# A change to a kernel

A Trainium2 kernel in raw Bass. Each change is traced through the code before it is run; then its result is given, and at the end why.

## The inputs

From the reference program:

~~~python
D_MODEL = 1024
BATCH = 1
SEQ = 256
DEPTH = 2
HEAD_DIM = 64
SB_HEADS = D_MODEL // 256
SB_WIDTH = SB_HEADS * HEAD_DIM
CV_WIDTH = D_MODEL // 4
CV_KERNEL = 31
DL_HEADS = D_MODEL // 128
DL_WIDTH = DL_HEADS * HEAD_DIM
MIX_WIDTH = SB_WIDTH + CV_WIDTH + DL_WIDTH
IN_WIDTH = 3 * SB_WIDTH + 2 * CV_WIDTH + 3 * DL_WIDTH
DL_PATTERN = ((128, 1), (512, 4), (2048, 16))
BLOCK = 128
ROPE_THETA = 10000.0
N_MEM = 256
X_HEADS = 4
X_HEAD_DIM = D_MODEL // X_HEADS
D_FF = 2816
FFN_KERNEL = 3
EPS = 1e-6
kernel_name = 'hybrid_stickbreak_conformer_dilated'
_drawn_inputs = setup_inputs
def setup_inputs(seed: int = 0) -> dict:
    key = jax.random.key(seed)
    ks = jax.random.split(key, 32)
    f32 = jnp.float32
    def dense(k, shape, fan_in):
        return jax.random.normal(k, shape, f32) * (fan_in ** -0.5)
    def gain(k, shape):
        return 1.0 + 0.02 * jax.random.normal(k, shape, f32)
    def bias(k, shape):
        return 0.02 * jax.random.normal(k, shape, f32)
    offset = jax.random.randint(ks[2], (BATCH, 1), 0, 1024, dtype=jnp.int32)
    positions = (offset + jnp.arange(SEQ, dtype=jnp.int32)[None, :]).astype(jnp.int32)
    return {
        'x': jax.random.normal(ks[0], (BATCH, SEQ, D_MODEL), f32),
        'mem': jax.random.normal(ks[1], (BATCH, N_MEM, D_MODEL), f32),
        'positions': positions,
        'mix_norm_pre': gain(ks[3], (DEPTH, D_MODEL)),
        'w_in': dense(ks[4], (DEPTH, D_MODEL, IN_WIDTH), D_MODEL),
        'cv_w': dense(ks[5], (DEPTH, CV_KERNEL, CV_WIDTH), CV_KERNEL),
        'cv_b': bias(ks[6], (DEPTH, CV_WIDTH)),
        'cv_ln_g': gain(ks[7], (DEPTH, CV_WIDTH)),
        'cv_ln_b': bias(ks[8], (DEPTH, CV_WIDTH)),
        'cv_pw_w': dense(ks[9], (DEPTH, CV_WIDTH, CV_WIDTH), CV_WIDTH),
        'cv_pw_b': bias(ks[10], (DEPTH, CV_WIDTH)),
        'w_out': dense(ks[11], (DEPTH, MIX_WIDTH, D_MODEL), MIX_WIDTH),
        'mix_norm_post': gain(ks[12], (DEPTH, D_MODEL)),
        'x_norm_pre': gain(ks[13], (DEPTH, D_MODEL)),
        'mem_norm': gain(ks[14], (DEPTH, D_MODEL)),
        'x_wq': dense(ks[15], (DEPTH, D_MODEL, D_MODEL), D_MODEL),
        'x_wk': dense(ks[16], (DEPTH, D_MODEL, D_MODEL), D_MODEL),
        'x_wv': dense(ks[17], (DEPTH, D_MODEL, D_MODEL), D_MODEL),
        'x_wo': dense(ks[18], (DEPTH, D_MODEL, D_MODEL), D_MODEL),
        'x_norm_post': gain(ks[19], (DEPTH, D_MODEL)),
        'ffn_norm_pre': gain(ks[20], (DEPTH, D_MODEL)),
        'ffn_w_up': dense(ks[21], (DEPTH, D_MODEL, 2 * D_FF), D_MODEL),
        'ffn_conv_w': dense(ks[22], (DEPTH, FFN_KERNEL, 2 * D_FF), FFN_KERNEL),
        'ffn_conv_b': bias(ks[23], (DEPTH, 2 * D_FF)),
        'ffn_w_down': dense(ks[24], (DEPTH, D_FF, D_MODEL), D_FF),
        'ffn_norm_post': gain(ks[25], (DEPTH, D_MODEL)),
    }
def setup_inputs(seed=0):
    import zlib
    import numpy as np
    out = dict(_drawn_inputs(seed))
    spreads = {}
    factors = {'cv_ln_g': 3.689,
     'cv_ln_b': 4.655,
     'mix_norm_post': 2.884,
     'x_norm_pre': 3.329,
     'x_norm_post': 3.29,
     'ffn_norm_pre': 2.988,
     'ffn_conv_b': 2.858,
     'ffn_norm_post': 4.114,
     'cv_pw_b': 2.975}
    for name, (base, spread) in spreads.items():
        noise = np.random.default_rng([zlib.crc32(name.encode()), seed]).standard_normal(out[name].shape)
        drawn = base * np.exp(spread * noise) if base else spread * noise
        out[name] = jnp.asarray(drawn.astype(out[name].dtype))
    for name, factor in factors.items():
        out[name] = (out[name] * factor).astype(out[name].dtype)
    return out
~~~

## The kernel

This version passes the check below. Parts that the changes do not touch are left out, as marked.

~~~python
from contextlib import ExitStack
import numpy as np
import concourse.bass as bass
from concourse import mybir
F32 = mybir.dt.float32
F32R = mybir.dt.float32r
BF16 = mybir.dt.bfloat16
I32 = mybir.dt.int32
ACT = mybir.ActivationFunctionType
ALU = mybir.AluOpType
AX_X = mybir.AxisListType.X
P = 128
DEPTH = 2
D = 1024
SEQ = 256
TOK = SEQ // P
KC = D // P
HD = 64
SB_W, CV_W, DL_W = 256, 256, 512
DL_HEADS = DL_W // HD
CV_K = 31
D_FF = 2816
# ... lines 23 to 25 left out
NT = 512
HALF = HD // 2
UNITS = 2
GW = UNITS * NT
PER_TILE = KC // UNITS
UP_TILES = 2 * D_FF // NT
# ... lines 32 to 40 left out
G_XO = G_XQ + 2 * PER_TILE
G_UP = G_XO + 2 * PER_TILE
G_DOWN = G_UP + UP_TILES * PER_TILE
GROUPS = G_DOWN + 2 * DOWN_GROUPS
RING = 4
AHEAD = RING - 1
HELD = 4
def held(g):
    return G_XO <= g < G_XO + HELD or G_UP <= g < G_UP + HELD
def load_order(g):
    u = g % GROUPS - G_UP
    return g if not 0 <= u < 2 * HELD else g + (HELD if u < HELD else -HELD)
def used_before(g):
    return g + 1 - (RING + HELD if G_XO <= g < G_UP + 2 * HELD + RING else RING)
# ... lines 55 to 75 left out
        self.engine, self.sem, self.n = engine, sem, 0
# ... lines 77 to 83 left out
    def __init__(self, sem, per_layer, before=0, unit=1):
        self.sem, self.per_layer, self.before, self.unit = sem, per_layer, before, unit
    def at(self, layer, n):
        return (layer * self.per_layer + (self.before + n)) * self.unit
def hybrid_trunk(nc, x, mem, pos, consts, gains, params, pw, stream, out):
    with ExitStack() as ctx:
        def sb(name, cols, dt=F32):
            return ctx.enter_context(nc.sbuf_tensor(name, [P, cols], dt))
        def signal(name, per_layer, before=0, unit=1):
            return Signal(ctx.enter_context(nc.semaphore(name)), per_layer, before, unit)
# ... lines 94 to 96 left out
        arena = sb("arena", ARENA)
        gT = nc.alloc_sbuf_tensor_at("gT", [P, 2 * FFC * SEQ], F32R, offset=base)
        assert 2 * g_bytes <= ARENA * 4
        gT_tile = lambda j, part: gT[:, (2 * j + part) * 2 * SEQ:(2 * j + part + 1) * 2 * SEQ]
        held_at = 14 * 1024
        held_hi = nc.alloc_sbuf_tensor_at("held_hi", [P, HELD * GW], F32R, offset=base + held_at)
        held_lo = nc.alloc_sbuf_tensor_at("held_lo", [P, HELD * GW], F32R, offset=base + held_at + HELD * GW * 4)
        assert held_at + 2 * HELD * GW * 4 <= ARENA * 4
        raw = sb("raw", RING * GW)
        whi = sb("whi", RING * GW, F32R)
# ... lines 107 to 114 stand in the diff
        mT_lo = sb("mT_lo", KC * SEQ, F32R)
        memn = sb("memn", TOK * D)
        KT = sb("KT", KC * SEQ)
        V = sb("V", TOK * D)
        gpre = sb("gpre", D)
        gpost = sb("gpost", D)
        par = sb("par", PC)
        pww = sb("pww", 2 * CV_W)
        cst = sb("cst", CC)
        trig = sb("trig", TOK * 2 * HALF)
        stat = sb("stat", 96)
        posi = sb("posi", TOK, I32)
        junk = sb("junk", TOK * D, BF16)
# ... lines 128 to 138 left out
        qr, kr = sb_a[:, 0:TOK * NT], sb_a[:, TOK * NT:2 * TOK * NT]
        ra, rb = sb_a[:, 2 * TOK * NT:2 * TOK * NT + NT], sb_a[:, 2 * TOK * NT + NT:2 * TOK * NT + 2 * NT]
        dqT = part(4 * SEQ).rearrange("p (c n) -> p c n", c=4)
        dkT = part(4 * SEQ).rearrange("p (c n) -> p c n", c=4)
        dlv = part(TOK * NT)
# ... lines 144 to 146 left out
        sms = [[sm0[:, 0:AW], sm0[:, AW:2 * AW]], [V[:, NT:NT + AW], V[:, D + NT:D + NT + AW]]]
        pT = part(2 * AW).rearrange("p (h n) -> p h n", h=2)
        sb_w = [a.rearrange("p c n -> p (c n)")[:, 0:2 * AW] for a in (dqT, dkT)]
        rows = [xn[:, 0:TOK * NT], xn[:, TOK * NT:2 * TOK * NT]]
        taken[0] = 0
        qT = part(KC * SEQ).rearrange("p (c n) -> p c n", c=KC)
        xp = part(2 * TOK * SEQ).rearrange("p (b t n) -> p b t n", b=2, t=TOK)
        xpT = part(2 * SEQ)
        assert taken[0] * 4 <= held_at
        def home(g):
            hi, lo = (held_hi, held_lo) if held(g) else (whi, wlo)
            s = slice(g % RING * GW, (g % RING + 1) * GW)
# ... lines 159 to 174 stand in the diff
        tri = cst[:, CC_TRI:CC_TRI + P]
        ones = cst[:, CC_ONE:CC_ONE + P]
        sbmask = cst[:, CC_SB:CC_SB + 2 * AW]
        negm = cst[:, CC_NEG:CC_NEG + AW]
        mult = cst[:, CC_MUL:CC_MUL + AW]
        raw_in = [signal(f"raw_in{s}", GROUPS // RING, unit=16) for s in range(RING)]
        w_hi = signal("w_hi", GROUPS)
        w_lo = signal("w_lo", GROUPS)
        w_used = signal("w_used", GROUPS, before=RING)
# ... lines 184 to 253 left out
        mix_hi = signal("mix_hi", KC)
        mix_lo = signal("mix_lo", KC)
        rows_in = signal("rows_in", 3 * TOK)
        rows_tr = signal("rows_tr", TOK)
        qT_in = signal("qT_in", 2 + TOK)
        q_half = signal("q_half", 1)
        xs_done = signal("xs_done", X_HEADS)
        xnb = signal("xnb", X_HEADS)
        xe_done = signal("xe_done", X_HEADS)
        xp_ready = signal("xp_ready", X_HEADS)
        xp_tr = signal("xp_tr", X_HEADS)
        xpT_in = signal("xpT_in", X_HEADS)
        xo_done = signal("xo_done", X_HEADS)
# ... lines 267 to 272 stand in the diff
        gv_done = signal("gv_done", UP_TILES)
        g_hi = signal("g_hi", UP_TILES)
        g_lo = signal("g_lo", UP_TILES)
        half_set = signal("half_set", 0, before=1)
        dve_chain = ctx.enter_context(nc.semaphore("dve_chain"))
        act_chain = ctx.enter_context(nc.semaphore("act_chain"))
        out_done = signal("out_done", 0, before=TOK, unit=16)
        def st(i, n=1):
# ... lines 281 to 285 left out
        def chunks(buf, b, t):
            return buf[:, :].rearrange("p (c n) -> p c n", c=KC)[:, 4 * b:4 * b + 4, t * P:(t + 1) * P]
        def blocks(ps, n=4):
            return ps[:, 0:n * P].rearrange("p (c n) -> p c n", c=n)
        block = ctx.enter_context(nc.Block())
        @block.sync
        def _(sp_):
            tiles = lambda a: a.rearrange("(t p) n -> p t n", p=P)
            sp_.dma_start(cst[:, 0:CC_TRI], consts[:, 0:CC_TRI]).then_inc(head_in.sem, 16)
            sp_.dma_start(memn[:, 0:D], mem[0:P, :]).then_inc(mem0_in.sem, 16)
            sp_.dma_start(gpre[:, :], gains[0, MEM_G, :].partition_broadcast(P)).then_inc(mgain_in.sem, 16)
            sp_.dma_start(memn[:, D:2 * D], mem[P:2 * P, :]).then_inc(mem1_in.sem, 16)
            for s in range(2):
                sp_.dma_start(raw[:, s * GW:(s + 1) * GW], stream[s]).then_inc(raw_in[s].sem, 16)
            sp_.dma_start(h[:, :].rearrange("p (t n) -> p t n", t=TOK), tiles(x)).then_inc(x_in.sem, 16)
            for s in range(2, RING):
                sp_.dma_start(raw[:, s * GW:(s + 1) * GW], stream[s]).then_inc(raw_in[s].sem, 16)
            sp_.dma_start(cst[:, CC_TRI:CC], consts[:, CC_TRI:CC]).then_inc(cst_in.sem, 16)
            for g in range(RING, DEPTH * GROUPS):
                s = g % RING
                sp_.wait_ge(w_lo.sem, g + 1 - RING)
                sp_.dma_start(raw[:, s * GW:(s + 1) * GW], stream[load_order(g)]).then_inc(raw_in[s].sem, 16)
            for t in range(TOK):
                sp_.wait_ge(h_ready.sem, h_ready.at(DEPTH, 2 * (t + 1) - 2 * TOK))
                sp_.dma_start(out[t * P:(t + 1) * P, :], h[:, t * D:(t + 1) * D]).then_inc(out_done.sem, 16)
# ... lines 311 to 367 left out
        def _(act):
            own = Chain(act, act_chain)
            def memory_hi(l, t, n0=0):
                for b in range(2):
                    act.wait_ge(mt_tr.sem, mt_tr.at(l, n0 + 2 * t + b + 1))
                    act.activation(chunks(mT_hi, b, t), blocks(psCD[b]), ACT.Copy).then_inc(mt_hi.sem, 1)
            def split_group(l, g):
                s = g % RING
                act.wait_ge(raw_in[s].sem, raw_in[s].at(l, g // RING + 1))
                act.wait_ge(w_used.sem, w_used.at(l, used_before(g)))
                act.activation(home(g)[0], raw[:, s * GW:(s + 1) * GW], ACT.Copy).then_inc(w_hi.sem, 1)
# ... lines 379 to 398 left out
            for l in range(DEPTH):
                split_to = [RING]
                def split(upto):
                    upto = min(upto, GROUPS * (DEPTH - l) - 1)
                    for g in range(split_to[0], upto + 1):
                        split_group(l, g)
                    split_to[0] = max(split_to[0], upto + 1)
# ... lines 406 to 408 left out
                def squares_first(bank_set, g_end):
                    act.wait_ge(w_used.sem, w_used.at(l, g_end))
                    for t in range(TOK):
                        square_y(t, 0, bank_set)
                def turn(i, halves, g_end):
# ... lines 414 to 421 left out
                    for n, bank_set, _, g in halves:
                        act.wait_ge(w_used.sem, w_used.at(l, g))
# ... lines 424 to 431 left out
                def turn_to_up():
# ... lines 433 to 438 left out
                    act.wait_ge(w_used.sem, w_used.at(l, G_XO + 6))
# ... lines 440 to 442 left out
                    act.wait_ge(w_used.sem, w_used.at(l, G_XO + 2 * PER_TILE))
# ... lines 444 to 448 left out
                def input_hi(i, t):
                    for b in range(2):
                        act.wait_ge(xt_tr.sem, xt_tr.at(l, 2 * TOK * i + 2 * t + b + 1))
                        act.activation(chunks(xT_hi, b, t), blocks(psCD[b]), ACT.Copy).then_inc(xt_hi.sem, 1)
                def transposed_in(dst, src, g_end, arrived):
                    act.wait_ge(w_used.sem, w_used.at(l, g_end))
                    for b in range(2):
                        act.activation(dst[:, b * 2 * SEQ:(b + 1) * 2 * SEQ], src[b], ACT.Copy).then_inc(arrived.sem, 1)
                def v_rows(n, src, g_end):
                    act.wait_ge(w_used.sem, w_used.at(l, g_end))
                    for t in range(TOK):
                        act.activation(V[:, t * D + n * NT:t * D + (n + 1) * NT], src[t], ACT.Copy).then_inc(V_in.sem, 1)
# ... lines 461 to 475 left out
                def p_columns(c):
                    for r in range(2):
# ... lines 478 to 480 left out
                        act.activation(pT[:, r, :], psCD[r][:, 0:AW], ACT.Copy).then_inc(pT_in.sem, 1)
# ... lines 482 to 504 left out
                act.wait_ge(w_used.sem, w_used.at(l, G_CV + PER_TILE))
                def columns(dst, ready, arrived):
                    for t in range(TOK):
                        act.wait_ge(ready.sem, ready.at(l, t + 1))
                        act.activation(dst[:, :, t * P:(t + 1) * P], blocks(psCD[t]), ACT.Copy).then_inc(arrived.sem, 1)
                act.activation(sig, accs[1][1][:, :], ACT.Sigmoid).then_inc(cv_sig.sem, 1)
# ... lines 511 to 519 left out
                act.wait_ge(w_used.sem, w_used.at(l, G_DLV + PER_TILE))
                for t in range(TOK):
                    act.activation(dlv[:, t * NT:(t + 1) * NT], accs[1][t][:, :], ACT.Copy).then_inc(dlv_in.sem, 1)
# ... lines 523 to 544 left out
                act.wait_ge(w_used.sem, w_used.at(l, G_SBV + PER_TILE // 2))
                act.activation(sbv, accs[1][0][:, :], ACT.Copy).then_inc(sbv_in.sem, 1)
# ... lines 547 to 558 left out
                mixed_hi(1, sbo_done, 2, psAB[1][:, 0:SEQ])
                for c in range(2):
                    act.wait_ge(ln_tb.sem, ln_tb.at(l, c + 1))
                    act.activation(sil[:, c * SEQ:(c + 1) * SEQ], psCD[c][:, 0:SEQ], ACT.Silu,
                                   scale=par[:, PC_LNG + c:PC_LNG + c + 1],
                                   bias=par[:, PC_LNB + c:PC_LNB + c + 1]).then_inc(silu.sem, 1)
                v_rows(0, [accs[1][t][:, :] for t in range(TOK)], G_WV0 + PER_TILE)
                split(G_OUT + AHEAD)
                for c in range(2):
                    mixed_hi(2 + c, pw_done, c + 1, psCD[c][:, 0:SEQ], par[:, PC_PWB + c:PC_PWB + c + 1])
# ... lines 569 to 573 left out
                v_rows(1, psAB, G_WV1 + PER_TILE)
                split(G_XQ + PER_TILE - 1)
                input_hi(1, 1)
                def rows_out(bank_set, dst, g_end):
                    act.wait_ge(w_used.sem, w_used.at(l, g_end))
                    for t in range(TOK):
                        act.activation(dst[:, t * NT:(t + 1) * NT], accs[bank_set][t][:, :], ACT.Copy).then_inc(rows_in.sem, 1)
                def exp_head(hd):
# ... lines 582 to 584 left out
                    for t in range(TOK):
                        e = act.activation(xp[:, hd % 2, t, :], psAB[hd % 2][:, t * SEQ:(t + 1) * SEQ], ACT.Exp,
                                           bias=st(S_XNB + 2 * (hd % 2) + t), scale=(D // X_HEADS) ** -0.5,
                                           accum_out=st(S_XDEN + 2 * (hd % 2) + t))
                    e.then_inc(xe_done.sem, 1)
                def xp_columns(hd):
# ... lines 591 to 593 left out
                    act.activation(xpT, psCD[0][:, :], ACT.Copy).then_inc(xpT_in.sem, 1)
                def crossed_hi(hd):
                    act.wait_ge(xo_done.sem, xo_done.at(l, hd + 1))
                    act.activation(oT_hi[:, hd * 2 * SEQ:(hd + 1) * 2 * SEQ], psCD[1][:, :], ACT.Copy).then_inc(xo_hi.sem, 1)
# ... lines 598 to 600 left out
                for t in range(TOK):
                    act.wait_ge(rows_tr.sem, rows_tr.at(l, t + 1))
                    act.activation(qT[:, 0:4, t * P:(t + 1) * P], blocks(psCD[t]), ACT.Copy).then_inc(qT_in.sem, 1)
# ... lines 604 to 607 left out
                for b, (done, n) in enumerate(((q_half, 1), (w_used, G_XQ + 2 * PER_TILE))):
                    act.wait_ge(done.sem, done.at(l, n))
                    act.activation(qT[:, 4 + 2 * b:6 + 2 * b, :].rearrange("p c n -> p (c n)"), accs[1][b][:, :],
                                   ACT.Copy).then_inc(qT_in.sem, 1)
# ... lines 612 to 622 left out
                split(G_XO + 4 + AHEAD)
                crossed_hi(3)
                turn_to_up()
                split(G_UP + 2 * HELD + 2)
                rows_out(1, rows[0], G_UP + HELD)
                split(G_UP + 2 * HELD + 3)
                rows_out(0, rows[1], G_UP + 2 * HELD)
# ... lines 630 to 636 stand in the diff
                        act.wait_ge(gv_done.sem, gv_done.at(l, j - 1))
                    for c in range(4):
                        fc = (FFC if c >= 2 else 0) + 2 * j + c % 2
                        e = act.activation(y[:, c, :], up_chunk(j, c), ACT.Identity,
# ... lines 641 to 646 stand in the diff
                        act.wait_ge(g_lo.sem, g_lo.at(l, j - 1))
                    act.activation(ffg[j % 2].rearrange("p (c n) -> p c n", c=2), ffy[j % 2][:, 0:2, :],
                                   ACT.Gelu_apprx_tanh).then_inc(gelu_done.sem, 1)
                def gate_hi(j):
                    act.wait_ge(gv_done.sem, gv_done.at(l, j + 1))
                    act.activation(gT_tile(j, 0), ffg[j % 2], ACT.Copy).then_inc(g_hi.sem, 1)
                gate(0)
                split(G_UP + 3 * PER_TILE)
                gate(1)
                gelu(0)
                split(G_UP + 3 * PER_TILE + 1)
                gate_hi(0)
                gelu(1)
                split(G_UP + 3 * PER_TILE + 2)
# ... lines 661 to 666 stand in the diff
                    gate_hi(j)
                if not ends(l, 2):
                    split(G_DOWN + 7 + AHEAD)
                    memory_hi(l, 0)
                    split(G_DOWN + 9 + AHEAD)
                    memory_hi(l, 1)
                split(G_DOWN + DOWN_GROUPS - 1 + AHEAD)
# ... lines 674 to 677 left out
        def _(dve):
            own = Chain(dve, dve_chain)
            tiny = lambda c: st(c, TOK)
            def split_group(l, g):
                s = g % RING
                cols = slice(s * GW, (s + 1) * GW)
                dve.wait_ge(w_hi.sem, w_hi.at(l, g + 1))
                hi, lo = home(g)
                dve.tensor_tensor(lo, raw[:, cols], hi.bitcast(F32), ALU.subtract).then_inc(w_lo.sem, 1)
            def mean_square(out_col, sq_col):
                return dve.tensor_scalar(st(out_col), st(sq_col), 1.0 / D, EPS, ALU.mult, ALU.add)
# ... lines 689 to 699 left out
            for t in range(TOK):
                for k in range(2):
                    cols = slice((2 * t + k) * HALF, (2 * t + k + 1) * HALF)
                    e = dve.tensor_scalar(turns_[:, cols], ang[:, cols], float(1 / (2 * np.pi)), 0.25 if k == 0 else 0.0,
                                          ALU.mult, ALU.add)
            own.link(e)
            nearest = 1.5 * 2.0 ** 23
            own.link(dve.tensor_scalar(turns_, turns_, nearest, -nearest, ALU.add, ALU.add))
# ... lines 708 to 712 left out
            for c in (part1, part2, part3):
                own.link(dve.scalar_tensor_tensor(ang, turns_, -c, ang, ALU.mult, ALU.add))
            for t in range(TOK):
                cols = slice(2 * t * HALF, (2 * t + 1) * HALF)
                e = dve.tensor_scalar(ang[:, cols], ang[:, cols], float(np.pi / 2), None, ALU.add)
# ... lines 718 to 721 left out
            for t in range(TOK):
                rows = slice(t * D, (t + 1) * D)
# ... lines 724 to 729 left out
            def memory_gain():
                for t in range(TOK):
                    dve.tensor_tensor(xn[:, t * D:(t + 1) * D], memn[:, t * D:(t + 1) * D], gpre[:, :],
                                      ALU.mult).then_inc(mg_done.sem, 1)
            def memory_lo(l, t, n0=0):
                for b in range(2):
                    dve.wait_ge(mt_hi.sem, mt_hi.at(l, n0 + 2 * t + b + 1))
                    dve.tensor_tensor(chunks(mT_lo, b, t), blocks(psCD[b]), chunks(mT_hi, b, t).bitcast(F32),
# ... lines 738 to 749 left out
            def norm_input(l, i, t):
                dve.wait_ge(h_sq.sem, h_sq.at(l, 2 * TOK * i + 2 * (t + 1)))
                own.link(dve.tensor_scalar(st(S_H0 + t), st(S_HSQ + 2 * t), 1.0 / D, EPS, ALU.mult, ALU.add))
                dve.scalar_tensor_tensor(st(S_HMS + t), st(S_HSQ + 2 * t + 1), 1.0 / D, st(S_H0 + t),
                                         ALU.mult, ALU.add).then_inc(h_ms.sem, 1)
            def norm_scale(l, i, t, n_gain):
                dve.wait_ge(gpre_in.sem, gpre_in.at(l, n_gain))
                dve.wait_ge(h_rs.sem, h_rs.at(l, TOK * i + t + 1))
                for n in range(2):
                    cols = slice(t * D + n * NT, t * D + (n + 1) * NT)
                    dve.scalar_tensor_tensor(xn[:, cols], h[:, cols], st(S_HRS + t),
                                             gpre[:, n * NT:(n + 1) * NT], ALU.mult, ALU.mult).then_inc(xn_ready.sem, 1)
# ... lines 762 to 766 left out
            for l in range(DEPTH):
                split_to = [RING]
                def split(upto):
                    upto = min(upto, GROUPS * (DEPTH - l) - 1)
                    for g in range(split_to[0], upto + 1):
                        split_group(l, g)
                    split_to[0] = max(split_to[0], upto + 1)
                def input_lo(i, t):
                    for b in range(2):
                        dve.wait_ge(xt_hi.sem, xt_hi.at(l, 2 * TOK * i + 2 * t + b + 1))
                        dve.tensor_tensor(chunks(xT_lo, b, t), blocks(psCD[b]),
                                          chunks(xT_hi, b, t).bitcast(F32), ALU.subtract).then_inc(xt_lo.sem, 1)
# ... lines 779 to 783 left out
                def output_first(i, bank_set, g_end, n_gain):
                    dve.wait_ge(w_used.sem, w_used.at(l, g_end))
# ... lines 786 to 791 left out
                def turn(i, halves, g_end):
                    def output_rest(t):
                        for n, bank_set, counts in halves:
                            dve.wait_ge(y_sq.sem, y_sq.at(l, counts[t]))
                            if n:
                                dve.scalar_tensor_tensor(st(S_YMS + t), st(S_YSQ + 2 * t + 1), 1.0 / D,
                                                         st(S_Y0 + t), ALU.mult, ALU.add).then_inc(y_ms.sem, 1)
# ... lines 799 to 826 left out
                def turn_to_up():
                    def second(t):
                        dve.wait_ge(y_sq.sem, y_sq.at(l, 2 * TOK + 2 * t + 2))
                        dve.scalar_tensor_tensor(st(S_YMS + t), st(S_YSQ + 2 * t + 1), 1.0 / D,
                                                 st(S_Y0 + t), ALU.mult, ALU.add).then_inc(y_ms.sem, 1)
                        output_gain(t, 1, 1)
                    def first(t):
# ... lines 834 to 853 left out
                def add_output(i, t):
                    dve.wait_ge(y_rs.sem, y_rs.at(l, TOK * i + t + 1))
                    for n in range(2):
                        cols = slice(t * D + n * NT, t * D + (n + 1) * NT)
                        dve.scalar_tensor_tensor(h[:, cols], xn[:, cols], st(S_YRS + t), h[:, cols],
                                                 ALU.mult, ALU.add).then_inc(h_ready.sem, 1)
                def rope(bank_set, dst, g_end, roped):
                    dve.wait_ge(w_used.sem, w_used.at(l, g_end))
                    for t in range(TOK):
# ... lines 863 to 877 left out
                        dve.tensor_tensor(d4[:, :, 1], a4[:, :, 1], b4[:, :, 0], ALU.add).then_inc(roped.sem, 1)
# ... lines 879 to 910 left out
                def conv_taps(lo, hi):
                    for j in range(lo, hi):
                        for c in range(2):
                            w = par[:, PC_CVW + c * CV_K + j:PC_CVW + c * CV_K + j + 1]
                            src, acc = gpad[:, c, j:j + SEQ], cacc[:, c * SEQ:(c + 1) * SEQ]
# ... lines 916 to 925 left out
                def sb_masked(c):
                    dve.wait_ge(z_done.sem, z_done.at(l, c + 1))
                    view = lambda a: a.rearrange("p (h n) -> p h n", h=2)
                    dve.scalar_tensor_tensor(view(zs), psA[:, :, 0:AW], HD ** -0.5, view(sbmask),
                                             ALU.mult, ALU.add).then_inc(zs_ready.sem, 1)
                def sb_keep(c):
                    dve.wait_ge(sp0_ready.sem, sp0_ready.at(l, c + 1))
                    dve.scalar_tensor_tensor(sp, zs, 0.0, sp, ALU.max, ALU.add).then_inc(sp_ready.sem, 1)
                def sb_between(c):
# ... lines 935 to 938 left out
                    dve.tensor_tensor(view(tt), psA[:, :, 0:AW], view(zs), ALU.add).then_inc(t_ready.sem, 1)
# ... lines 940 to 1006 left out
                mixed_lo(5, 0, accs[0][0][:, 0:SEQ])
                sb_between(1)
                for t in range(TOK):
                    dve.wait_ge(ln_tr.sem, ln_tr.at(l, t + 1))
                    own.link(dve.bn_stats(st(S_BN + 6 * t, 6), psCD[t][:, 0:CV_W]))
                    own.link(dve.bn_aggr(st(S_MV + 2 * t, 2), st(S_BN + 6 * t, 6)))
                    dve.tensor_scalar(st(S_LMS + t), st(S_MV + 2 * t + 1), EPS, None, ALU.add).then_inc(ln_ms.sem, 1)
                for t in range(TOK):
                    dve.wait_ge(ln_rs.sem, ln_rs.at(l, t + 1))
                    dve.tensor_scalar(lnn[:, t * CV_W:(t + 1) * CV_W], psCD[t][:, 0:CV_W], st(S_MV + 2 * t),
                                      st(S_LRS + t), ALU.subtract, ALU.mult).then_inc(ln_n.sem, 1)
                split(G_WV0 + 3 + AHEAD)
                mixed_lo(6, 1, psAB[1][:, 0:SEQ])
                split(G_OUT + AHEAD)
                for c in range(2):
                    mixed_lo(7 + c, 2 + c, psCD[c][:, 0:SEQ], par[:, PC_PWB + c:PC_PWB + c + 1])
# ... lines 1023 to 1028 left out
                def cross_max(hd):
                    dve.wait_ge(xs_done.sem, xs_done.at(l, hd + 1))
                    b = hd % 2
                    own.link(dve.tensor_reduce(st(S_XMX + 2 * b, 2),
                                               psAB[b][:, :].rearrange("p (t n) -> p t n", t=TOK), AX_X, ALU.max))
                    dve.tensor_scalar(st(S_XNB + 2 * b, 2), st(S_XMX + 2 * b, 2), -(D // X_HEADS) ** -0.5, None,
# ... lines 1035 to 1042 left out
                def crossed_lo(hd):
                    dve.wait_ge(xo_hi.sem, xo_hi.at(l, hd + 1))
                    cols = slice(hd * 2 * SEQ, (hd + 1) * 2 * SEQ)
                    dve.tensor_tensor(oT_lo[:, cols], psCD[1][:, :], oT_hi[:, cols].bitcast(F32),
# ... lines 1047 to 1055 left out
                crossed_lo(0)
                cross_max(3)
                cross_norm(3)
                split(G_XO + AHEAD)
                crossed_lo(1)
                split(G_XO + 2 + AHEAD)
                crossed_lo(2)
                split(G_XO + 4 + AHEAD)
# ... lines 1064 to 1069 stand in the diff
                    for k in range(2):
                        for c in range(4):
                            fc = (FFC if c >= 2 else 0) + 2 * j + c % 2
                            u = up_chunk(j, c)
                            shift = k + 1
                            if k and c == 0:
                                dve.wait_ge(own.sem, own.n)
                            e = dve.scalar_tensor_tensor(y[:, c, shift:SEQ], u[:, 0:SEQ - shift],
                                                         par[:, PC_FW + 3 * fc + 1 - k:PC_FW + 3 * fc + 2 - k],
                                                         y[:, c, shift:SEQ], ALU.mult, ALU.add)
# ... lines 1080 to 1082 left out
                    e.then_inc(y_conv.sem, 1)
# ... lines 1084 to 1091 left out
                split(G_UP + 2 * HELD + 3)
                up_taps(0)
                split(G_UP + 3 * PER_TILE)
                gated(0)
                split(G_UP + 3 * PER_TILE + 1)
                up_taps(1)
                gated_lo(0)
                gated(1)
                split(G_UP + 3 * PER_TILE + 2)
# ... lines 1101 to 1106 stand in the diff
                    gated_lo(j)
                if not ends(l, 2):
                    split(G_DOWN + 6 + AHEAD)
                    dve.wait_ge(gpre_in.sem, gpre_in.at(l, 3))
                    memory_gain()
                    split(G_DOWN + 7 + AHEAD)
                    memory_lo(l, 0)
                    split(G_DOWN + 9 + AHEAD)
# ... lines 1115 to 1120 left out
        def _(pe):
            pe.nop().then_inc(w_used.sem, RING)
            pe.wait_ge(head_in.sem, 16)
            def flip(dst, src, n=4):
                for i in range(n):
                    e = pe.transpose(dst[:, i * P:(i + 1) * P], src[:, i * P:(i + 1) * P], ident)
                return e
            def memory(l, t):
                pe.wait_ge(mg_done.sem, mg_done.at(l, t + 1))
                for b in range(2):
                    pe.wait_ge(mt_lo.sem, mt_lo.at(l, 2 * t + b - 1))
                    flip(psCD[b], xn[:, t * D + b * NT:t * D + (b + 1) * NT]).then_inc(mt_tr.sem, 1)
            for t in range(TOK):
                pe.wait_ge(mg_done.sem, mg_done.at(0, t - TOK + 1))
                for b in range(2):
                    if t:
                        pe.wait_ge(mt_lo.sem, mt_lo.at(0, b + 1 - 2 * TOK))
                    flip(psCD[b], xn[:, t * D + b * NT:t * D + (b + 1) * NT]).then_inc(mt_tr.sem, 1)
            pe.wait_ge(mt_lo.sem, mt_lo.at(0, 0))
            for l in range(DEPTH):
                def product(g0, groups, lhs, outs, k0=0, k_of=KC, width=NT, order=None):
                    hi, lo = lhs
                    per = GW // width
                    for g in range(g0, g0 + groups):
                        s = g % RING
                        pe.wait_ge(w_lo.sem, w_lo.at(l, g + 1))
                        for u in range(per):
                            k = k0 + (g - g0) * per + u
                            c = k if order is None else order[k]
                            cols = slice(s * GW + u * width, s * GW + (u + 1) * width)
                            for t in range(TOK):
                                a_hi = hi[:, c * SEQ + t * P:c * SEQ + (t + 1) * P]
                                a_lo = lo[:, c * SEQ + t * P:c * SEQ + (t + 1) * P]
                                pe.matmul(outs[t], a_hi, whi[:, cols], start=k == 0, stop=False)
                                pe.matmul(outs[t], a_hi, wlo[:, cols], start=False, stop=False)
                                e = pe.matmul(outs[t], a_lo, whi[:, cols], start=False, stop=k == k_of - 1)
                        e.then_inc(w_used.sem, 1)
                def transposed_product(g0, groups, rhs, outs, k0=0, k_of=KC):
                    hi, lo = rhs
                    for g in range(g0, g0 + groups):
                        s = g % RING
                        pe.wait_ge(w_lo.sem, w_lo.at(l, g + 1))
                        for u in range(UNITS):
                            k = k0 + (g - g0) * UNITS + u
                            toks = slice(k * SEQ, (k + 1) * SEQ)
                            for c in range(4):
                                cols = slice(s * GW + u * NT + c * P, s * GW + u * NT + (c + 1) * P)
                                dst = feature_chunk(outs, c)[:, 0:SEQ]
                                pe.matmul(dst, whi[:, cols], hi[:, toks], start=k == 0 and c % 2 == 0, stop=False)
# ... lines 1170 to 1175 stand in the diff
                def first_product(i, g0, lhs, outs):
                    hi, lo = lhs
                    for t in range(TOK):
                        for g in range(g0, g0 + PER_TILE):
                            s = g % RING
                            if t == 0:
                                pe.wait_ge(w_lo.sem, w_lo.at(l, g + 1))
                                if g == g0 + PER_TILE - 1:
                                    inputs(i, 1)
                            if (g - g0) * UNITS % 4 == 0:
                                pe.wait_ge(xt_lo.sem, xt_lo.at(l, 2 * TOK * i + 2 * t + (g - g0) * UNITS // 4 + 1))
                            for u in range(UNITS):
                                k = (g - g0) * UNITS + u
                                cols = slice(s * GW + u * NT, s * GW + (u + 1) * NT)
                                a_hi = hi[:, k * SEQ + t * P:k * SEQ + (t + 1) * P]
                                a_lo = lo[:, k * SEQ + t * P:k * SEQ + (t + 1) * P]
                                pe.matmul(outs[t], a_hi, whi[:, cols], start=k == 0, stop=False)
                                pe.matmul(outs[t], a_hi, wlo[:, cols], start=False, stop=False)
                                e = pe.matmul(outs[t], a_lo, whi[:, cols], start=False, stop=k == KC - 1)
                            if t == TOK - 1:
                                e.then_inc(w_used.sem, 1)
                def one_tile(g, lhs, dst, k0, t, opens, closes):
                    hi, lo = lhs
                    whi_g, wlo_g = home(g)
                    for u in range(UNITS):
                        a = slice((k0 + u) * SEQ + t * P, (k0 + u) * SEQ + (t + 1) * P)
                        cols = slice(u * NT, (u + 1) * NT)
                        pe.matmul(dst, hi[:, a], whi_g[:, cols], start=opens and u == 0, stop=False)
                        pe.matmul(dst, hi[:, a], wlo_g[:, cols], start=False, stop=False)
                        e = pe.matmul(dst, lo[:, a], whi_g[:, cols], start=False, stop=closes and u == UNITS - 1)
                    return e
                def last_product(steps, lhs, k_of, order=None):
                    hi, lo = lhs
                    for t in range(TOK):
                        for g, k0, outs, ends in steps if not t else sorted(steps):
                            if not t:
                                pe.wait_ge(w_lo.sem, w_lo.at(l, g + 1))
                            s = g % RING
                            for u in range(UNITS):
                                c = k0 + u if order is None else order[k0 + u]
                                cols = slice(s * GW + u * NT, s * GW + (u + 1) * NT)
                                a_hi = hi[:, c * SEQ + t * P:c * SEQ + (t + 1) * P]
                                a_lo = lo[:, c * SEQ + t * P:c * SEQ + (t + 1) * P]
                                pe.matmul(acc[outs][t], a_hi, whi[:, cols], start=False, stop=False)
                                pe.matmul(acc[outs][t], a_hi, wlo[:, cols], start=False, stop=False)
                                e = pe.matmul(acc[outs][t], a_lo, whi[:, cols], start=False,
                                              stop=k0 + u == k_of - 1)
                            if t:
                                e.then_inc(w_used.sem, 1)
                            elif ends:
                                e.then_inc(y_tile0.sem, 1)
                X, O, M = (xT_hi, xT_lo), (oT_hi, oT_lo), (mT_hi, mT_lo)
                acc = [[accs[s][t][:, :] for t in range(TOK)] for s in range(2)]
                def inputs(i, t):
                    for b in range(2):
# ... lines 1231 to 1233 left out
                        flip(psCD[b], xn[:, t * D + b * NT:t * D + (b + 1) * NT]).then_inc(xt_tr.sem, 1)
                def rows_to_columns(src, ready, n0, done, n=4):
                    for t in range(TOK):
                        pe.wait_ge(ready.sem, ready.at(l, n0 + t + 1))
                        flip(psCD[t], src[:, t * n * P:(t + 1) * n * P], n).then_inc(done.sem, 1)
                def dl_scores(c):
                    for r in range(2):
# ... lines 1241 to 1243 left out
                        pe.matmul(psAB[r][:, 0:P], q[:, 0:P], k[:, 0:P], start=True, stop=True)
                        pe.matmul(psAB[r][:, P:AW], q[:, P:SEQ], k, start=True, stop=True).then_inc(s_done.sem, 1)
                def dl_flip(c):
                    for r in range(2):
                        pe.wait_ge(p_ready.sem, p_ready.at(l, 2 * c + r + 1))
                        flip(psCD[r], sms[c % 2][r], 3).then_inc(p_tr.sem, 1)
# ... lines 1250 to 1310 left out
                def stick_values(t):
                    for g in range(G_SBV, G_SBV + PER_TILE // 2):
                        if not t:
                            pe.wait_ge(w_lo.sem, w_lo.at(l, g + 1))
                        for u in range(2 * UNITS):
                            k = (g - G_SBV) * 2 * UNITS + u
                            cols = slice(g % RING * GW + u * SB_W, g % RING * GW + (u + 1) * SB_W)
                            dst = accs[1][0][:, t * SB_W:(t + 1) * SB_W]
# ... lines 1319 to 1323 left out
                        if t:
                            e.then_inc(w_used.sem, 1)
# ... lines 1326 to 1374 left out
                pe.wait_ge(mix_lo.sem, mix_lo.at(l, KC))
# ... lines 1376 to 1407 left out
                def last_queries(g):
                    pe.wait_ge(w_lo.sem, w_lo.at(l, g + 1))
                    for b in range(2):
                        for u in range(UNITS):
                            k = KC - UNITS + u
                            toks = slice(k * SEQ, (k + 1) * SEQ)
                            for c in range(2 * b, 2 * b + 2):
                                cols = slice(g % RING * GW + u * NT + c * P, g % RING * GW + u * NT + (c + 1) * P)
                                dst = feature_chunk(acc[1], c)[:, 0:SEQ]
                                pe.matmul(dst, whi[:, cols], xT_hi[:, toks], start=False, stop=False)
                                pe.matmul(dst, whi[:, cols], xT_lo[:, toks], start=False, stop=False)
                                e = pe.matmul(dst, wlo[:, cols], xT_hi[:, toks], start=False, stop=u == UNITS - 1 and c % 2 == 1)
                        e.then_inc((w_used if b else q_half).sem, 1)
                first_product(1, G_XQ, X, acc[0])
                transposed_product(G_XQ + PER_TILE, 2, X, acc[1])
                rows_to_columns(rows[0], rows_in, 0, rows_tr)
                transposed_product(G_XQ + PER_TILE + 2, 1, X, acc[1], k0=4)
# ... lines 1425 to 1437 left out
                def wo(hd, n, t):
                    at = wo_groups.index((hd, n))
                    if not t:
                        pe.wait_ge(w_lo.sem, w_lo.at(l, G_XO + at + 1))
                    e = one_tile(G_XO + at, O, acc[n][t], 2 * hd, t, hd == 0, hd == X_HEADS - 1)
                    if t:
                        e.then_inc(w_used.sem, 1)
# ... lines 1445 to 1468 left out
                def up(i, t):
                    g = G_UP + i
                    if not t:
                        pe.wait_ge(w_lo.sem, w_lo.at(l, g + 1))
                    k0 = i % HELD * UNITS
                    if k0 % 4 == 0:
                        pe.wait_ge(xt_lo.sem, xt_lo.at(l, 4 * TOK + 2 * t + k0 // 4 + 1))
                    e = one_tile(g, X, acc[i // HELD][t], k0, t, k0 == 0, i % HELD == HELD - 1)
# ... lines 1477 to 1484 stand in the diff
                    e.then_inc(u_tr.sem, 1)
                for i in range(6):
                    up(i, 0)
                inputs(2, 1)
                for i in range(6, 2 * HELD):
                    up(i, 0)
                for i in range(HELD, 2 * HELD):
                    up(i, 1)
# ... lines 1493 to 1508 stand in the diff
                    if g == 7 and not ends(l, 2):
                        pe.wait_ge(y_conv.sem, y_conv.at(l, UP_TILES))
                        memory(l, 0)
                    if g == 9 and not ends(l, 2):
                        memory(l, 1)
                g, last = G_DOWN + DOWN_GROUPS, DOWN_GROUPS - RING
                pe.wait_ge(y_conv.sem, y_conv.at(l, UP_TILES))
                product(g, last, G, acc[0], k_of=FFC, order=g_order)
                last_product([(g + j, 2 * j, 0, j == DOWN_GROUPS - 1) for j in range(last, DOWN_GROUPS)], G, FFC, g_order)
    return nc
def _weight_groups(a):
    def tiles(w, width=NT):
        k, n = w.shape
        per = GW // width
        v = w.reshape(k // P // per, per, P, n // width, width)
        return v.transpose(3, 0, 2, 1, 4).reshape(-1, P, GW)
    layers = []
    for l in range(DEPTH):
# ... lines 1527 to 1530 left out
        up = a["ffn_w_up"][l].reshape(D, 2, FFC // 2, 2 * P).transpose(0, 2, 1, 3).reshape(D, 2 * D_FF)
        w_out = a["w_out"][l].reshape(KC, P, D)[list(MIX_ORDER)].reshape(D, D)
        wo = tiles(a["x_wo"][l])[[0, 4, 1, 5, 2, 3, 6, 7]]
        layers += [k[:PER_TILE], tiles(w_in[:, dl:dl + NT]), tiles(w_in[:, cv:dl]),
                   tiles(w_in[:, dl + NT:]), tiles(w_in[:, 0:2 * SB_W]),
# ... lines 1536 to 1560 left out
    before = np.concatenate([np.arange(SEQ)[None, :] > i, j > i], axis=1)
# ... lines 1562 to 1589 left out
~~~

## The check

Each version is built for the chip and then run in the instruction-level simulator with its race detector on. The run must end, and the outputs must be finite and agree with the reference within bounds. A version can fail by a data race, a semaphore race, a deadlock, NaN or inf, wrong values, a read of memory that it has not written, or a refusal by the build. The simulator fills memory that was never written with NaN and refuses most reads of bytes that still belong to an earlier tile. The race detector takes semaphore waits and drains, with what follows from them, as order. Queue order serves between TensorE's matmuls and transposes, except in the row-tile case below; on another engine it does not order a compute instruction's write after an earlier compute instruction's read, whatever the distance. It also counts as data races, when nothing orders them, two engines on one PSUM bank and 32-partition quadrant, reads included; two matmuls from different row tiles of one tiling mode into one bank and quadrant; and two Pool instructions in which different Q7 cores both read or both write the same 16 partitions, the cores being counted from each operand's start partition. A wait on an engine's compute instruction covers its earlier compute instructions. Most reads of SBUF or PSUM bytes last written under another tensor's name are refused, padding included.

## Change 1, to the kernel above

~~~diff
--- before.py
+++ after.py
@@ -107,8 +107,9 @@
         wlo = sb("wlo", RING * GW, F32R)
         h = sb("h", TOK * D)
         xn = sb("xn", TOK * D)
-        xT_hi = sb("xT_hi", KC * SEQ, F32R)
-        xT_lo = sb("xT_lo", KC * SEQ, F32R)
+        xT = sb("xT", 2 * KC * SEQ, F32R)
+        xT_hi, xT_lo = xT[:, 0:KC * SEQ], xT[:, KC * SEQ:2 * KC * SEQ]
+        xT_both = xT[:, :].rearrange("p (s k n) -> p s k n", s=2, k=KC)
         oT_hi = sb("oT_hi", KC * SEQ, F32R)
         oT_lo = sb("oT_lo", KC * SEQ, F32R)
         mT_hi = sb("mT_hi", KC * SEQ, F32R)
@@ -159,16 +160,22 @@
             return hi[:, s], lo[:, s]
         ffy = [KT[:, b * 4 * SEQ:(b + 1) * 4 * SEQ].rearrange("p (c n) -> p c n", c=4) for b in range(2)]
         ffg = [V[:, b * 2 * SEQ:(b + 1) * 2 * SEQ] for b in range(2)]
-        def bank(name):
-            return ctx.enter_context(nc.psum_tensor(name, [P, NT], F32))
-        accs = [[bank(f"acc{s}{t}") for t in range(TOK)] for s in range(2)]
+        ffu = V[:, D:D + 4 * SEQ]
+        acc2 = [ctx.enter_context(nc.psum_tensor(f"acc{s}", [P, TOK, NT], F32)) for s in range(2)]
+        accs = [[a[:, t] for t in range(TOK)] for a in acc2]
         psA = ctx.enter_context(nc.psum_tensor("psAB", [P, 2, NT], F32))
         psAB = [psA[:, 0], psA[:, 1]]
         psC = ctx.enter_context(nc.psum_tensor("psCD", [P, 2, NT], F32))
         psCD = [psC[:, 0], psC[:, 1]]
-        up_banks = [psAB, accs[1], psCD, accs[0]]
+        up_banks = [psAB, [a[:, :] for a in accs[0]]]
         def up_chunk(j, c):
-            return up_banks[j % 4][c // 2][:, c % 2 * SEQ:(c % 2 + 1) * SEQ]
+            if j < 2:
+                return up_banks[j][c // 2][:, c % 2 * SEQ:(c % 2 + 1) * SEQ]
+            return ffu[:, c * SEQ:(c + 1) * SEQ]
+        def up_halves(j, n):
+            return up_pair(j, n // 2)[:, n % 2]
+        def up_pair(j, n):
+            return ((psC, acc2[1]) if j % 2 == 0 else (psA, acc2[0]))[n]
         attended = accs[1][1][:, 0:SEQ]
         y_banks = [[a[:, :] for a in accs[0]], [a[:, :] for a in accs[1]], psAB]
         ident = cst[:, CC_ID:CC_ID + P]
@@ -267,6 +274,8 @@
         xo_hi = signal("xo_hi", X_HEADS)
         xo_lo = signal("xo_lo", X_HEADS)
         u_tr = signal("u_tr", 2)
+        u_lo = signal("u_lo", 2 * (UP_TILES - 2))
+        u_sum = signal("u_sum", UP_TILES - 2)
         y_tap2 = signal("y_tap2", UP_TILES)
         y_conv = signal("y_conv", UP_TILES)
         gelu_done = signal("gelu_done", UP_TILES)
@@ -630,7 +639,7 @@
                 def gate(j):
                     y = ffy[j % 2]
                     if j >= 2:
-                        act.wait_ge(w_used.sem, w_used.at(l, G_UP + (j + 1) * PER_TILE))
+                        act.wait_ge(u_sum.sem, u_sum.at(l, j - 1))
                     else:
                         act.wait_ge(u_tr.sem, u_tr.at(l, j + 1))
                     if j >= 2:
@@ -641,6 +650,13 @@
                                            scale=par[:, PC_FW + 3 * fc + 2:PC_FW + 3 * fc + 3],
                                            bias=par[:, PC_FB + fc:PC_FB + fc + 1])
                     e.then_inc(y_tap2.sem, 1)
+                def up_low(j):
+                    act.wait_ge(w_used.sem, w_used.at(l, G_UP + (j + 1) * PER_TILE))
+                    if j > 2:
+                        act.wait_ge(y_conv.sem, y_conv.at(l, j))
+                    for n in range(2):
+                        act.activation(ffu[:, n * 2 * SEQ:(n + 1) * 2 * SEQ].rearrange("p (c n) -> p c n", c=2),
+                                       up_pair(j, n)[:, :, SEQ:2 * SEQ], ACT.Copy).then_inc(u_lo.sem, 1)
                 def gelu(j):
                     act.wait_ge(y_conv.sem, y_conv.at(l, j + 1))
                     if j >= 2:
@@ -661,6 +677,8 @@
                 gate_hi(1)
                 for j in range(2, UP_TILES):
                     split(G_UP + (j + 1) * PER_TILE - 1 + AHEAD)
+                    up_low(j)
+                    split(G_UP + (j + 1) * PER_TILE + AHEAD)
                     gate(j)
                     split(G_UP + (j + 1) * PER_TILE + 1 + AHEAD)
                     gelu(j)
@@ -1064,6 +1082,12 @@
                 crossed_lo(3)
                 dve.wait_ge(gpost_in.sem, gpost_in.at(l, 1))
                 turn_to_up()
+                def up_sum(j):
+                    for n in range(2):
+                        dve.wait_ge(u_lo.sem, u_lo.at(l, 2 * (j - 2) + n + 1))
+                        lo = ffu[:, n * 2 * SEQ:(n + 1) * 2 * SEQ].rearrange("p (c n) -> p c n", c=2)
+                        e = dve.tensor_tensor(lo, up_pair(j, n)[:, :, 0:SEQ], lo, ALU.add)
+                    e.then_inc(u_sum.sem, 1)
                 def up_taps(j):
                     y = ffy[j % 2]
                     dve.wait_ge(y_tap2.sem, y_tap2.at(l, j + 1))
@@ -1101,6 +1125,8 @@
                 gated_lo(1)
                 for j in range(2, UP_TILES):
                     split(G_UP + (j + 1) * PER_TILE - 1 + AHEAD)
+                    up_sum(j)
+                    split(G_UP + (j + 1) * PER_TILE + AHEAD)
                     up_taps(j)
                     split(G_UP + (j + 1) * PER_TILE + 1 + AHEAD)
                     gated(j)
@@ -1170,6 +1196,23 @@
                                 pe.matmul(dst, whi[:, cols], lo[:, toks], start=False, stop=False)
                                 e = pe.matmul(dst, wlo[:, cols], hi[:, toks], start=False,
                                               stop=k == KC - 1 and c % 2 == 1)
+                        e.then_inc(w_used.sem, 1)
+                def halves_product(j, first=0, groups=PER_TILE):
+                    for g in range(G_UP + j * PER_TILE + first, G_UP + j * PER_TILE + first + groups):
+                        s = g % RING
+                        pe.wait_ge(w_lo.sem, w_lo.at(l, g + 1))
+                        for u in range(UNITS):
+                            k = (g - G_UP - j * PER_TILE) * UNITS + u
+                            for c in range(4):
+                                cols = slice(s * GW + u * NT + c * P, s * GW + u * NT + (c + 1) * P)
+                                dst = up_halves(j, c)
+                                both = dst.rearrange("p (s n) -> p s n", s=2)
+                                if k == KC - 1:
+                                    pe.matmul(dst[:, 0:SEQ], wlo[:, cols], xT_both[:, 0, k, :], start=False, stop=False)
+                                    e = pe.matmul(both, whi[:, cols], xT_both[:, :, k, :], start=False, stop=True)
+                                else:
+                                    pe.matmul(both, whi[:, cols], xT_both[:, :, k, :], start=k == 0, stop=False)
+                                    e = pe.matmul(dst[:, 0:SEQ], wlo[:, cols], xT_both[:, 0, k, :], start=False, stop=False)
                         e.then_inc(w_used.sem, 1)
                 def feature_chunk(outs, c):
                     return outs[c // 2][:, c % 2 * SEQ:(c % 2 + 1) * SEQ]
@@ -1477,8 +1520,8 @@
                     if t:
                         e.then_inc(w_used.sem, 1)
                 def up_flip(j):
+                    pe.wait_ge(rows_in.sem, rows_in.at(l, (j + 2) * TOK))
                     for t in range(TOK):
-                        pe.wait_ge(rows_in.sem, rows_in.at(l, (j + 1) * TOK + t + 1))
                         for c in range(4):
                             e = pe.transpose(up_chunk(j, c)[:, t * P:(t + 1) * P],
                                              rows[j][:, t * NT + c * P:t * NT + (c + 1) * P], ident)
@@ -1493,16 +1536,17 @@
                 for i in range(HELD):
                     up(i, 1)
                 up_flip(0)
-                transposed_product(G_UP + 2 * PER_TILE, 1, X, up_banks[2])
+                halves_product(2, 0, 1)
                 up_flip(1)
-                transposed_product(G_UP + 2 * PER_TILE + 1, 3, X, up_banks[2], k0=2)
-                for j in range(3, UP_TILES):
-                    if j >= 4:
-                        pe.wait_ge(y_conv.sem, y_conv.at(l, j - 3))
-                    transposed_product(G_UP + j * PER_TILE, PER_TILE, X, up_banks[j % 4])
+                halves_product(2, 1, 3)
+                pe.wait_ge(y_conv.sem, y_conv.at(l, 2))
+                halves_product(3)
+                for j in range(4, UP_TILES):
+                    pe.wait_ge(u_sum.sem, u_sum.at(l, j - 3))
+                    halves_product(j)
                 G = tuple(gT[:, part * 2 * SEQ:] for part in range(2))
                 g_order = [4 * (k // 2) + k % 2 for k in range(FFC)]
-                pe.wait_ge(y_conv.sem, y_conv.at(l, UP_TILES - 2))
+                pe.wait_ge(u_sum.sem, u_sum.at(l, UP_TILES - 3))
                 for g in range(DOWN_GROUPS):
                     pe.wait_ge(g_lo.sem, g_lo.at(l, g + 1))
                     product(G_DOWN + g, 1, G, psAB, k0=2 * g, k_of=FFC, order=g_order)
~~~

### Trace

1. The hunks in order.
 - `xT` (2·2048 F32R columns) replaces `xT_hi` and `xT_lo`, which become views; `xT_both` is [P,2,8,256].
 - `ffu = V[:, D:D+4*SEQ]`; `acc0` and `acc1` become [P,2,512] PSUM tensors; `up_banks` keeps psAB and accs[0]; `up_halves` and `up_pair` are new.
 - Semaphores `u_lo` (18 per layer) and `u_sum` (9 per layer) are added.
 - ACT: `gate(j>=2)` waits `u_sum`; `up_low(j)` is new; one `split` is added per trip.
 - DVE: `up_sum(j)` is new, with the same extra `split`.
 - PE: `halves_product` is new; `up_flip` waits once; the up loop and the wait before down change.

2. Space and shapes. SBUF columns are unchanged: 2048+2048 becomes 4096. PSUM has acc0, acc1, psAB and psCD at two banks each, eight in all. `accs[s][t] = a[:, t]` is a [P,512] view made the way `psA[:, 0]` is, so slices such as `accs[1][1][:, 0:SEQ]` keep their meaning. `chunks(buf…)` slices `buf[:, :]`, which a view also accepts.

3. Legality of the new matmuls. `both` is [P,2,256], 512 fp32, one bank. Moving `xT_both[:, :, k, :]` is [P,2,256] with an outer step of 2048 elements, and partitions come from dim 0. The stationary operand is 128 columns. This fits one bank and the 512-column limit.

4. Accumulation flags. For k=0, each c has its own bank: `pe.matmul(both, whi…, start=k == 0)` clears and sets all 512 columns, then `wlo` adds into 0:256. Middle k add both ways. At k=7 `wlo` goes first and `both` closes the whole bank with stop. The left half is whi·xhi + wlo·xhi and the right half whi·xlo, whose sum is the former three-term product. With `first=1`, g is G_UP+9 and k=2, so no second start occurs. Correct.

5. Is `up_flip(1)` safe in accs[0], which holds the raw tile it replaces? `up(i,t)` fills acc[0] for i<4; `rows_out(0, rows[1], …)` copies both t. Each t of the flip writes both banks, so both copies must be over. `rows_in.at(l, (j + 2) * TOK)` is 6 for j=1: two query copies, two of acc[1], two of acc[0]. The single wait was strengthened for exactly this. For j=0 it is 4, which also frees acc[1].

6. `halves_product(2, 0, 1)` writes psCD and acc1. The readers of acc1 are the `rows_out(1…)` copies, covered by `rows_in` 4. The last readers of psCD are the `xt_hi` and `xt_lo` splits; `up(i,1)` waits xt_lo up to 4·2+2+2=12, the last one. Meanwhile ACT and DVE read psAB and acc0 for tiles 0 and 1: other banks.

7. `halves_product(3)` writes psAB and acc0. `y_conv.at(l, 2)` means `up_taps(0)` and `up_taps(1)` are complete. Those waited `y_tap2`, so `gate(0)` and `gate(1)` are complete too. Covered.

8. Tile j≥4 reuses the pair of j-2. At j=4 the wait is u_sum 1, `up_sum(2)`; at j=10 it is 7, `up_sum(8)`. `up_sum` itself waited for both `u_lo` increments, so ACT's reads of those banks are covered as well.

9. ACT against DVE on banks. Within tile 2, `up_sum` n=0 reads psCD after u_lo 1, while ACT may still read acc1 for n=1. These are different banks. n=1 waits u_lo 2. Tile 10 waits 17 and 18, the full count of 18; layer 1 starts from 18. PE at that time writes the other pair. No collision.

10. The bytes of `ffu`. V[:, 1024:2048] is clear of `ffg` at 0:1024. It last held cross-attention values, read by PE; `up_low(2)` waits `w_used` at G_UP+12, issued on PE after those products, so it follows them. ACT's older `v_rows` writes precede them through the same chain.

11. Reuse of `ffu` in the loop. `up_low(3)` waits y_conv 3, which is `up_taps(2)`; that one waited `y_tap2` 3, which follows `gate(2)`. So both DVE's and ACT's own reads of tile 2 come first by semaphore, not by queue. At j=10 the wait is y_conv 10, `up_taps(9)`. For j=2 no earlier `ffu` reader exists.

12. Same-engine read after write. DVE `up_sum(j)` writes `ffu` and DVE `up_taps(j)` reads it; the Trainium skill warns that DVE order does not secure this. The path is u_sum to `gate(j)` (`u_sum.at(l, j - 1)`, 1 for j=2) to `y_tap2` to DVE's wait. Secured. The in-place add uses equal access patterns, with one PSUM and one SBUF input, within the skill's limit of one PSUM tensor input.

13. The removed wait. `gate` lost its `w_used` wait, but it now reads SBUF behind `u_sum`, which rests on `up_low`'s `w_used`. The `gv_done` guard on `ffy` remains.

14. Deadlock, j=2. ACT splits to G_UP+14, needing group 10 used; PE has 8–11 split already and uses them. `up_low(2)` needs group 11. `split` to 15 needs group 11; `gate(2)`; `split` to 16 needs group 12, tile 3's first, which needs only y_conv 2 and w_lo 13, both available. j=3: 18 needs 14; `up_low(3)` needs 15 and y_conv 3, already on its way on DVE; 20 needs group 16, tile 4, gated by u_sum 1. j=10: G_DOWN+2 needs G_UP+42, G_DOWN+3 needs G_UP+43, and G_DOWN+4 needs group G_DOWN, gated by u_sum 8 and g_lo 1, both done by `up_sum(9)` and `gated_lo(0)`. DVE's splits match ACT's position by position. No cycle appears.

15. Down projection. u_sum 8 is tile 9, the last on psAB and acc0. `memory(l,0)` flips into psCD at g==7 after `y_conv` UP_TILES, past `up_sum(10)`. acc[0] also waits that value. Next-layer writes into V: PE has waited y_conv 11, so any write behind a later PE signal follows `up_taps(10)`. The next layer's `sms` writes are left out, so their exact waits are unseen.

16. Do moved names break a read? All of `xT` is written before `halves_product(2)` by the xt_lo waits of step 6, and `ffu` by `up_low` before `up_sum`. Parameter columns in `gate` and the taps are untouched.

17. Weighing. No fault was found. The riskiest access is the single `ffu` buffer shared by ACT and DVE over tiles; `act.wait_ge(y_conv.sem, y_conv.at(l, j))` together with `u_sum` closes it. The bank hand-over is closed by `u_sum.at(l, j - 3)`. The forecast is a pass, with residual doubt in the lines left out.

Verdict before the run: it passes the check (chance of passing: 87 in 100).

### Result

The version passed the check. It also gave the right result on a Trainium2 chip.

## Why change 1 passed

A near version failed with a data race:

~~~text
PsumBankConflict: PSUM bank conflict (core 0): PE WRITE(acc0) and the earlier Activation READ(acc0) both use PSUM bank 1, partitions 0-31, and nothing orders them: the earlier instruction is Activation instruction #217 and engine PE is only synchronized with Activation instructions through #216.
Prior Instruction I-1156 : ACT Activation out=[dt.float32@xn_set+1536:[[2048, 128], [1, 512]]] in=[dt.float32@acc0_set+512:[[1024, 128], [1, 512]], 0, 1, 0] func=ActivationFunctionType.Copy  update:S[rows_in]++1
[cut]
~~~

From that version to this one:

~~~diff
--- before.py
+++ after.py
@@ -1198,6 +1198,6 @@
                                               stop=k == KC - 1 and c % 2 == 1)
                         e.then_inc(w_used.sem, 1)
-                def halves_product(j):
-                    for g in range(G_UP + j * PER_TILE, G_UP + (j + 1) * PER_TILE):
+                def halves_product(j, first=0, groups=PER_TILE):
+                    for g in range(G_UP + j * PER_TILE + first, G_UP + j * PER_TILE + first + groups):
                         s = g % RING
                         pe.wait_ge(w_lo.sem, w_lo.at(l, g + 1))
@@ -1521,6 +1521,6 @@
                         e.then_inc(w_used.sem, 1)
                 def up_flip(j):
+                    pe.wait_ge(rows_in.sem, rows_in.at(l, (j + 2) * TOK))
                     for t in range(TOK):
-                        pe.wait_ge(rows_in.sem, rows_in.at(l, (j + 1) * TOK + t + 1))
                         for c in range(4):
                             e = pe.transpose(up_chunk(j, c)[:, t * P:(t + 1) * P],
@@ -1537,6 +1537,7 @@
                     up(i, 1)
                 up_flip(0)
+                halves_product(2, 0, 1)
                 up_flip(1)
-                halves_product(2)
+                halves_product(2, 1, 3)
                 pe.wait_ge(y_conv.sem, y_conv.at(l, 2))
                 halves_product(3)
~~~

The tightest place is `up_flip(1)`. The base kernel sent tile 1 to `accs[1]`, whose last readers were the `rows_out(1, rows[0], …)` copies, `rows_in` 3 and 4. The old per-`t` wait, 5 for `j=1, t=0`, therefore already covered them. The new `up_banks` sends tile 1 to `accs[0]`, the very banks that `rows_out(0, rows[1], …)` copies out as `rows_in` 5 and 6.

Each `t` of the flip writes chunks `c` 0 to 3, hence both banks, so both copies must be over before `t=0` reaches chunk 2. The hoisted `pe.wait_ge(rows_in.sem, rows_in.at(l, (j + 2) * TOK))` asks for 6.

The near version kept `(j + 1) * TOK + t + 1`, which is 5 at `t=0`. Its message fits and names the ACT side: a Copy reading `acc0` at +512, bank 1, into `xn` at +1536, which is `rows[1]` for `t=1`, updating `rows_in`. PE was ordered only through #216, one copy short. The PE writer is not identified by id; it is likely a transpose of `up_flip(1)` at `t=0`, chunk 2 or 3.

The deciding rule is that two engines may not share a PSUM bank and quadrant unordered. The message states it; the Trainium skill's PSUM page gives the same collision for the chip.

The trace in hindsight. Step 5 decided it: it saw that tile 1 now overwrites the raw tile it replaces, that each `t` writes both banks, and that the wait must reach 6. The near run confirms this. 

Recounted and matching: 12 for `xt_lo`, 18 for `u_lo`, `u_sum` 1, 7 and 8, and the split targets of step 14.

Step 10 (earlier uses of V) and step 15 (next layer's writes into V) rested partly on left-out lines. The pass settles both for the simulated schedule, along with the deadlock walk of step 14.

To carry over. When a change moves a PSUM destination to another bank pair, recount each kept wait against the last readers of the new banks. Where one loop trip writes every bank of the pair, the first trip needs the count of all those reads.
